# A change to a kernel

A Trainium2 kernel in Tile for eight cores. Each change is traced through the code before it is run; then its result is given, and at the end why.

## The inputs

From the reference program:

~~~python
D_MODEL = 1024
BATCH = 1
SEQ = 512
DEPTH = 2
CHUNK = 64
N_MIXERS = 2
POOL_WINDOWS = (2, 4, 8, 16)
N_POOL_GROUPS = len(POOL_WINDOWS)
POOL_GROUP_DIM = D_MODEL // N_POOL_GROUPS
CONV_WIDTH = 3
D_FF = ((8 * D_MODEL // 3 + 255) // 256) * 256
N_SUB = 3
N_MOD = 3
RMS_EPS = 1e-6
N_POOL_LAYERS = (DEPTH + 1) // 2
N_CONV_LAYERS = DEPTH // 2
DEPTH_2 = 1
D_MIX = D_MODEL
SB_HEADS = 8
SB_HEAD_DIM = 64
D_SB = SB_HEADS * SB_HEAD_DIM
D_RG = D_MIX - D_SB
RG_BLOCKS = 8
RG_BLOCK_DIM = D_RG // RG_BLOCKS
CONV_WIDTH_2 = 4
RG_C = 8.0
D_IN_PROJ = 3 * D_SB + 2 * D_RG
Q_BLOCK = 128
PEER_HEADS = 8
PEER_N_KEYS = 128
PEER_N_EXPERTS = PEER_N_KEYS * PEER_N_KEYS
PEER_D_KEY = 256
PEER_HALF = PEER_D_KEY // 2
PEER_TOPK = 16
TOKEN_CHUNK = 128
EPS = 1e-6
_drawn_inputs = setup_float32
def setup_float32(seed=0):
    out = dict(first_inputs(seed))
    for name, value in second_inputs(seed + 1).items():
        if name != "x":
            out[name + "_2"] = value
    return out
def setup_float32(seed=0):
    import zlib
    import numpy as np
    out = dict(_drawn_inputs(seed))
    spreads = {}
    factors = {'q_norm_2': 5.19,
     'k_norm_2': 5.398,
     'rg_b_a_2': 32.041,
     'rg_b_x_2': 8.0,
     'out_norm_sb_2': 9.241,
     'out_norm_rg_2': 9.088,
     'norm_ffn_2': 9.897}
    for name, (base, spread) in spreads.items():
        noise = np.random.default_rng([zlib.crc32(name.encode()), seed]).standard_normal(out[name].shape)
        drawn = base * np.exp(spread * noise) if base else spread * noise
        out[name] = __import__('jax').numpy.asarray(drawn.astype(out[name].dtype))
    for name, factor in factors.items():
        out[name] = (out[name] * factor).astype(out[name].dtype)
    return out
def setup_inputs():
    return {k: jnp.asarray(v).astype(jnp.bfloat16) for k, v in setup_float32(0).items()}
~~~

## The kernel

This version passes the check below. Parts that the changes do not touch are left out, as marked.

~~~python
import numpy as np
import concourse.bass as bass
import concourse.tile as tile
from concourse import mybir
BF = mybir.dt.bfloat16
F16 = mybir.dt.float16
F32 = mybir.dt.float32
I32 = mybir.dt.int32
U32 = mybir.dt.uint32
A = mybir.AluOpType
AF = mybir.ActivationFunctionType
AX = mybir.AxisListType
G8 = [list(range(8))]
ALL = ("core_a", "core_b", "hbm")
EPS = 1e-6
FW = (128, 128, 96)
def D(name, ap):
    pass
def input_shard_spec():
    return {
        "ffn_w_out": (None, None, ALL, None),
        "conv_w_out": (None, ALL, None),
# ... lines 23 to 30 left out
        "peer_u_2": (None, ALL, None),
        "peer_v_2": (None, ALL, None),
    }
def bc(ap, pos, shape):
    return ap.unsqueeze(pos).to_broadcast(shape)
def kernel(tc, ins, outs):
    nc = tc.nc
    out = outs[0]
    V, S, P, T, Q = nc.vector, nc.scalar, nc.gpsimd, nc.tensor, nc.sync
    pid = nc.partition_id()
    from contextlib import ExitStack
    with ExitStack() as es:
        cp = es.enter_context(tc.sbuf_pool(name="const", bufs=1))
        ps = es.enter_context(tc.psum_pool(name="ps", bufs=2))
# ... lines 45 to 50 left out
        def mm(shape=(128, 512), dt=F32, tag="mm", bufs=5):
            return ps.tile(list(shape), dt, name="ps_" + tag, tag=tag, bufs=bufs)
        def st(shape, dt=F32):
            return mm(shape, dt, tag="st", bufs=2)
        def sb(shape, dt, tag, bufs=2):
            return pools[0].tile(list(shape), dt, name=tag, tag=tag, bufs=bufs)
        def x8(shape, dt, name):
            return early.tile(list(shape), dt, name=name, tag="x8", bufs=4)
        def x4(shape, dt, name):
            return pools[0].tile(list(shape), dt, name=name, tag="x4", bufs=5)
        def one(shape, dt, name, pool=None):
            return (pool or cp).tile(list(shape), dt, name=name, tag=name, bufs=1)
        ME = mybir.EngineType
        prow = one([56, 128], BF, "prow")
        Q.dma_start(out=prow[0:8, :], in_=ins["c"][0].rearrange("(k p) -> k p", p=128))
        S.dma_start(out=prow[8:56, :], in_=ins["norm_g"][:, :, :].rearrange("l s (k p) -> (l s k) p", p=128))
        ada_t = {}
        def hold(dma, gate_):
            if gate_ is not None:
                tc.add_manual_dep(
                    dma.ins, gate_.ins.name,
                    mybir.DependencyInfo(mybir.DependencyClass.Sync, mybir.DependencyReason.DATA), reason="load window",
                )
        def load_ada(l, u, gate_=None, parts=1):
            t = wp.tile([128, 8, 384], BF, name="ada", tag="ada", bufs=3)
            n = 8 // parts
            for i in range(parts):
                hold(
                    Q.dma_start(
                        out=t[:, i * n : i * n + n, :],
# ... lines 81 to 89 left out
        for b in range(4):
            (S if b % 2 else Q).dma_start(out=xn[:, b, :], in_=xsrc[:, b, :])
        load_ada(0, 0, None, 2)
        brow = one([72, 2, 128], BF, "brow")
        S.dma_start(out=brow[:], in_=ins["ada_b"][:, :].rearrange("l (c p) -> c l p", p=128))
        win_t, wout_t = {}, {}
        def load_win(l, i, gate_=None, parts=1):
            w = wp.tile([128, 8, 2, 352], BF, name="win", tag="win", bufs=2)
            n = 8 // parts
            for j in range(parts):
                for h in range(2):
                    hold(
                        Q.dma_start(
                            out=w[:, j * n : j * n + n, h, :],
# ... lines 104 to 110 left out
        def load_wout(l, i, gate_=None):
            o = wp.tile([128, 3, 1024], BF, name="wout", tag="wout", bufs=2)
            hold(Q.dma_start(out=o[:, 0:2, :], in_=ins["ffn_w_out"][l, i, 0:256, :].rearrange("(f p) d -> p f d", p=128)), gate_)
            hold(Q.dma_start(out=o[0:96, 2, :], in_=ins["ffn_w_out"][l, i, 256:352, :]), gate_)
            wout_t[(l, i)] = o
        xo = early.tile([96, 1024], BF, name="xo", tag="xo", bufs=1)
        poolw = one([128, 4, 2, 256], BF, "poolw", wp)
        def load_first(g_):
            load_win(0, 0, g_, 2)
            for s in range(2):
                halo = (pid * 32 + 496) % 512 if s == 0 else pid * 32 + 240
                hold(Q.dma_start(out=xo[s * 48 : s * 48 + 16, :], in_=ins["x"][0, bass.ds(halo, 16), :]), g_)
                hold(Q.dma_start(out=xo[s * 48 + 16 : s * 48 + 48, :], in_=ins["x"][0, bass.ds(pid * 32 + s * 256, 32), :]), g_)
            load_wout(0, 0, g_)
            load_ada(0, 1, g_)
            load_ada(0, 2, g_)
            hold(Q.dma_start(out=poolw[:], in_=ins["pool_w"][0].rearrange("g (k p) n -> p g k n", p=128)), g_)
        inv = np.zeros((8, 2 * 4 * 32 + 1), np.float32)
        for c in range(8):
# ... lines 130 to 137 left out
        PROW = 56
# ... lines 139 to 147 left out
            def dup(r0, n, src):
                P.dma_start(
                    out=prow1[r0 : r0 + n, :].rearrange("r (h c) -> r h c", h=2), in_=src.unsqueeze(1).to_broadcast([n, 2, 64]),
                )
# ... lines 152 to 172 left out
        P.iota(posS[:], [[1, 50]], base=1, channel_multiplier=0, allow_small_or_imprecise_dtypes=True)
        prm = one([128, 109], F32, "prm")
        cond = one([128, 8], F16, "cond")
        bias = one([128, 2, 72], F32, "bias")
        def ada_mm(l, u, dst):
            p_ = st([128, 3])
            for m in range(3):
                for k in range(8):
                    T.matmul(
                        p_[:, m : m + 1], ada_t[(l, u)][:, k, m * 128 : m * 128 + 128], cond[:, k : k + 1],
                        start=k == 0, stop=k == 7,
                    )
            return V.tensor_copy(dst, p_[:])
        def xchg(dst, src, stream=None, **pat):
            with tc.collective(replica_groups=G8, shared_outs=[dst], sems=1, stream=stream) as cc:
                inc = cc.remote_dma_broadcast_einops(dst, src, remote_sem=cc.sems[0], **pat)
                cc.wait_inc(cc.sems[0], inc, acquire=[dst])
        s1, sh, gate = {}, {}, {}
        def finish_mod(l, u, raw):
# ... lines 192 to 195 left out
            g0 = 8 + (l * 3 + u) * 8
            V.scalar_tensor_tensor(a_[:], mf[:, 8:16], 1.0, prm[:, g0 : g0 + 8], A.add, A.mult)
            g_ = one([128, 8], F32, f"gt{l}{u}")
            if u == 1:
                if l == 0:
                    V.tensor_tensor(g_[:], mf[:, 16:24], prm[:, 56:64], A.mult)
                else:
                    V.tensor_copy(g_[:], mf[:, 16:24])
            else:
                V.tensor_scalar_mul(g_[:], mf[:, 16:24], 0.5)
            s1[(l, u)], sh[(l, u)], gate[(l, u)] = a_, mf[:, 0:8], g_
        RS = 0.375
        def rsqrt(dst, src, scale, shape, tag, eps=EPS, alloc=sb):
            v = alloc(shape, F32, tag + "v")
            t = alloc(shape, F32, tag + "t")
            y = alloc(shape, F32, tag + "y")
            V.tensor_scalar(v[:], src, scale, eps, A.mult, A.add)
            V.tensor_scalar(y[:].bitcast(I32), v[:].bitcast(I32), -0.5, float(0x5F3759DF), A.mult, A.add)
            V.tensor_tensor(t[:], y[:], y[:], A.mult)
            V.tensor_tensor(t[:], t[:], v[:], A.mult)
            V.scalar_tensor_tensor(t[:], t[:], -10.0 / 3.0, t[:], A.add, A.mult)
            return V.scalar_tensor_tensor(dst, t[:], 5.0, y[:], A.add, A.mult)
# ... lines 218 to 221 left out
        S.activation(cond[:], prT_ps[:, 0:8], AF.Silu)
        V.tensor_copy(prm[:, 0:56], prT_ps[:])
        ssq = one([128, 4], F32, "ssq")
        for b in range(4):
            scr = early.tile([128, 1024], BF, name="scr", tag="scr", bufs=2)
            if b % 2:
                S.activation(scr[:], xn[:, b, :], AF.Square, accum_out=ssq[:, b : b + 1])
            else:
                V.scalar_tensor_tensor(scr[:], xn[:, b, :], 1.0, xn[:, b, :], A.mult, A.mult, accum_out=ssq[:, b : b + 1])
        m0s = one([128, 3], F32, "m0s")
# ... lines 232 to 238 left out
        for b in range(4):
            if b % 2:
                V.tensor_scalar(xh[:, b, :], xn[:, b, :], rs0[:, b : b + 1], RS, A.mult, A.mult)
            else:
                V.tensor_scalar(xh[:, b, :], xn[:, b, :], rs0[:, b : b + 1], RS, A.mult, A.mult)
        bps = st([128, 2, 72], BF)
# ... lines 245 to 249 left out
        for k in range(8):
# ... lines 251 to 253 left out
            if k % 2:
                S.activation(hm0[:, k, :], tp[:], AF.Identity, scale=s1[(0, 0)][:, k : k + 1], bias=sh[(0, 0)][:, k : k + 1])
            else:
                V.tensor_scalar(hm0[:, k, :], tp[:], s1[(0, 0)][:, k : k + 1], sh[(0, 0)][:, k : k + 1], A.mult, A.add)
        xs = []
# ... lines 259 to 265 left out
        def load_conv(g_):
            for j in range(3):
                hold(
                    Q.dma_start(
                        out=convw[:, :, j, :],
                        in_=ins["conv_w_in"][0, :, bass.ds(pid * 128 + j * 1024, 128)].rearrange("(k p) n -> p k n", p=128),
                    ),
                    g_,
                )
            hold(Q.dma_start(out=convo[:], in_=ins["conv_w_out"][0]), g_)
        def load_proj(g_, js):
            for j in js:
                hold(
                    Q.dma_start(
                        out=projw[:, :, j, :],
                        in_=ins["w_in_2"][0, :, bass.ds(pid * 64 + j * 512, 64)].rearrange("(k p) n -> p k n", p=128),
                    ),
                    g_,
                )
        def load_rg(g_):
            hold(Q.dma_start(out=rgw[:, 0, :], in_=ins["rg_w_a_2"][0, 0]), g_)
            hold(Q.dma_start(out=rgw[:, 1, :], in_=ins["rg_w_x_2"][0, 0]), g_)
        def load_skn(g_):
            hold(Q.dma_start(out=skn[:], in_=ins["peer_sub_keys_2"][0, bass.ds(pid, 1)].rearrange("h t n k -> n (h t) k")), g_)
        def evac_gate(dst, src, g, n):
            LASTP[0] = S.activation(dst, src, AF.Copy, scale=g)
        XO = [xs[s][:, :, 16:48] for s in range(2)]
        ST = ["A", "B"]
        LASTP = [None]
        LASTR = [None]
        hall = [None, None]
        part = [None, None]
        def send_h(s, h):
            r = x4([128, 8, 8, 32], F16, "hall")
            xchg(r[:].rearrange("p r k j -> p r (k j)"), h[:].rearrange("p k j -> p (k j)"), ST[s], repeat="R p f -> S p R f")
            hall[s] = r
        def send_part(s, pt, w):
            r = (x8 if w > 256 else x4)([128, 8, w], F16, "recv")
            xchg(r[:], pt[:].rearrange("p r k j -> p r (k j)"), ST[s], rearrange="R p S f -> S p R f")
            part[s] = r
        def c_ffn(s, l, i, u):
            rhs = (lambda k: hm0[:, k, s * 256 : s * 256 + 256]) if (l, i) == (0, 0) else (lambda k: hall_s[:, :, k, :])
            hall_s = hall[s]
            w = win_t[(l, i)]
            g = sb([128, 3, 256], F16, "g")
            for f, fw in enumerate(FW):
                pp_ = []
                for h in range(2):
# ... lines 314 to 317 left out
                    if h == 0:
                        sl = sb([128, 256], F32, "sl")
                        S.activation(sl[0:fw, :], p_[0:fw, :], AF.Silu)
                    else:
                        V.tensor_tensor(g[0:fw, f, :], sl[0:fw, :], p_[0:fw, :], A.mult)
                    yield
            wide = (l, i) == (0, 0)
            pt = x8([128, 8, 8, 48], F16, "part48") if wide else x4([128, 8, 8, 32], F16, "part")
            if wide:
                parts48[s] = pt
            w = wout_t[(l, i)]
            for dp in range(4):
# ... lines 330 to 336 left out
                for e in range(2):
                    dk = dp * 2 + e
                    dst = pt[:, :, dk, 16:48] if wide else pt[:, :, dk, :]
                    evac_gate(dst, p_[:, e, :].rearrange("p (r j) -> p r j", j=32), gate[(l, u)][:, dk : dk + 1], dk)
                if wide and dp % 2:
                    ks = slice(dp * 2 - 2, dp * 2 + 2)
                    V.tensor_copy(pt[:, 1:8, ks, 0:16], pt[:, 0:7, ks, 32:48])
                    if s == 0:
                        V.memset(pt[:, 0, ks, 0:16], 0.0)
                    else:
                        V.tensor_copy(pt[:, 0, ks, 0:16], parts48[0][:, 7, ks, 32:48])
                if dp == 3:
                    send_part(s, pt, 384 if wide else 256)
                yield
        uu = [sb([128, 258], F16, f"u{s}", 1) for s in range(2)]
        def c_conv(s):
            hs_ = hall[s]
            ps_ = {}
            for j in (1, 2, 0):
# ... lines 356 to 361 left out
                elif j == 2:
                    if s == 0:
                        V.memset(uu[0][:, 0:2], 0.0)
                    else:
                        V.tensor_copy(uu[1][:, 0:2], uu[0][:, 256:258])
                    V.tensor_tensor(uu[s][:, 2:258], cg[:], ps_[2][:], A.mult)
                else:
                    bg = sb([128, 256], F32, "bg")
                    S.activation(bg[:], ps_[0][:], AF.Copy)
# ... lines 371 to 388 left out
        def stat(x, tw, tag):
            sq = sb([128, 8, tw], BF, "sq" + tag)
            S.activation(sq[:], x, AF.Square)
            return sq
        def norm_mod(x, tw, a_, b_, dst, tag, sq=None, alloc=sb):
            sh_ = [128, 8, tw]
            y = alloc(sh_, F32, "y" + tag)
            P.tensor_tensor(y[:], x, bc(a_, 2, sh_), A.mult)
            if sq is None:
                sq = stat(x, tw, tag)
            p_ = st([128, tw])
            for k in range(8):
                T.matmul(p_[:], onesb[:], sq[:, k, :], start=k == 0, stop=k == 7)
            r = alloc([128, tw], F32, "rstd" + tag)
            rsqrt(r[:], p_[:], 1.0 / 1024, [128, tw], "rn" + tag, alloc=alloc)
            if b_ is None:
                return V.scalar_tensor_tensor(dst, y[:], RS, bc(r[:], 1, sh_), A.mult, A.mult)
            V.scalar_tensor_tensor(y[:], y[:], RS, bc(r[:], 1, sh_), A.mult, A.mult)
            return V.tensor_tensor(dst, y[:], bc(b_, 2, sh_), A.add)
        def reduce_(s, x, n, loads):
            p_ = st([128, 8, n // 8])
            for r in range(8):
                T.matmul(p_[:].rearrange("p k j -> p (k j)"), idf[:], part[s][:, r, :], start=r == 0, stop=r == 7)
            g_ = V.tensor_tensor(x, p_[:], x, A.add)
            LASTR[0] = g_
            for f in loads:
                f(g_)
        parts48 = [None, None]
        def h_pool(s, loads=()):
            x = xs[s]
            reduce_(s, x[:], 384, loads)
            sq = stat(x[:], 48, "p")
            yield
            h = sb([128, 8, 48], F16, "hp")
            norm_mod(x[:], 48, s1[(0, 1)][:], sh[(0, 1)], h[:], "p", sq)
            if s == 0:
                V.tensor_scalar_mul(h[:, :, 0:16], h[:, :, 0:16], invt[:, 256:257])
            c2 = sb([128, 8, 48], F16, "c2", 1)
            V.tensor_tensor(c2[:, 2:8, 1:48], h[:, 2:8, 1:48], h[:, 2:8, 0:47], A.add)
            c4_ = sb([128, 8, 48], F16, "c4", 2)
            V.tensor_tensor(c4_[:, 2:8, 3:48], c2[:, 2:8, 3:48], c2[:, 2:8, 1:46], A.add)
            yield
            p_ = st([128, 8, 32])
            q_ = mm([128, 8, 32])
            for g in range(4):
                for o in range(2):
                    for k in range(2):
                        T.matmul(
                            q_[:, g * 2 + o, :], poolw[:, g, k, o * 128 : o * 128 + 128], h[:, g * 2 + k, 16:48],
                            start=k == 0, stop=k == 1,
                        )
            mx = sb([128, 8, 32], F32, "mx")
            V.tensor_tensor(mx[:], q_[:], bc(gate[(0, 1)][:], 2, [128, 8, 32]), A.mult)
            V.tensor_tensor(XO[s], XO[s], mx[:], A.subtract)
            for g, sft in enumerate(((0, 1), (0,), (0, 4), (0, 4, 8, 12))):
                for o in range(2):
                    for k in range(2):
                        for n, j in enumerate(sft):
                            src = h if g == 0 else c4_
                            T.matmul(
                                p_[:, g * 2 + o, :], poolw[:, g, k, o * 128 : o * 128 + 128], src[:, g * 2 + k, 16 - j : 48 - j],
                                start=k == 0 and n == 0, stop=k == 1 and n == len(sft) - 1,
                            )
            V.tensor_tensor(mx[:], p_[:], ivg[:, s], A.mult)
            V.tensor_tensor(XO[s], XO[s], mx[:], A.add)
            sq = stat(XO[s], 32, "a")
            yield
            hn = sb([128, 8, 32], F16, "hown")
            g_ = norm_mod(XO[s], 32, s1[(0, 2)][:], sh[(0, 2)], hn[:], "a", sq)
            send_h(s, hn)
            if s == 0:
                load_ada(1, 2, g_)
                load_conv(g_)
            else:
                load_wout(1, 0, g_)
            yield
        def h_norm(s, l, u, loads=(), after=()):
            reduce_(s, XO[s], 256, loads)
            sq = stat(XO[s], 32, "a")
            yield
            hn = sb([128, 8, 32], F16, "hown")
            g_ = norm_mod(XO[s], 32, s1[(l, u)][:], sh[(l, u)], hn[:], "a", sq)
            send_h(s, hn)
            for f in after:
                f(g_)
            yield
        LASTH = [None]
        def h_last(s, loads=()):
            reduce_(s, XO[s], 256, loads)
            sq = stat(XO[s], 32, "a")
            yield
            xo1 = x1[:, :, s * 32 : s * 32 + 32]
            norm_mod(XO[s], 32, prm[:, 64:72], None, xo1, "a", sq)
            sq = stat(xo1, 32, "a")
            yield
            hn = sb([128, 8, 32], F16, "hown")
            LASTH[0] = norm_mod(xo1, 32, prm[:, 72:80], None, hn[:], "a", sq)
            send_h(s, hn)
            yield
        def weave(comp, *events):
            events = sorted(events, key=lambda e: e[0])
            n = 0
            for _ in comp:
                n += 1
                while events and events[0][0] <= n:
                    for f in events.pop(0)[1:]:
                        f() if callable(f) else next(f)
            for e in events:
                for f in e[1:]:
                    f() if callable(f) else next(f)
        def warm(n):
            w_ = ps.tile([128, 512], F32, name="warm", tag="warm", bufs=1)
            for _ in range(n):
                T.matmul(w_[:], onesb[:], hm0w[:], start=True, stop=True)
        def step(gen, n=1):
            for _ in range(n):
                next(gen)
        mods = {}
        def mods_send(name, subs):
            ms = one([128, 3 * len(subs)], F32, name + "s")
            mr = one([128, 8, 3 * len(subs)], F32, name + "r")
            for n, (l, u) in enumerate(subs):
                ada_mm(l, u, ms[:, n * 3 : n * 3 + 3])
            xchg(mr[:], ms[:], "M", repeat="R p m -> S p R m")
            mods[name] = (mr, subs)
        def mods_done(name):
            mr, subs = mods[name]
            for n, (l, u) in enumerate(subs):
                finish_mod(l, u, mr[:, :, n * 3 : n * 3 + 3])
        def own_x():
            for q in range(2):
                xp = st([128, 4, 96], BF)
                for k in range(4):
                    T.transpose(xp[:, k, :], xo[:, (q * 4 + k) * 128 : (q * 4 + k) * 128 + 128], idb[0:96, 0:96])
                for s in range(2):
                    V.tensor_copy(xs[s][:, q * 4 : q * 4 + 4, :], xp[:, :, s * 48 : s * 48 + 48])
        def params():
            prT2 = st([128, 53], BF)
            T.transpose(prT2[:], prow1[:], idb[0:53, 0:53])
            V.tensor_copy(prm[:, 56:109], prT2[:])
        ivg = one([128, 2, 8, 32], F32, "ivg", early)
        def mods_pool():
            mods_done("mA")
            for s in range(2):
                iv = invt[:, s * 128 : s * 128 + 128].rearrange("p (g j) -> p g j", g=4)
                V.tensor_tensor(
                    ivg[:, s].rearrange("p (g o) j -> p g o j", o=2), bc(iv, 2, [128, 4, 2, 32]),
                    bc(gate[(0, 1)][:].rearrange("p (g o) -> p g o", o=2), 3, [128, 4, 2, 32]), A.mult,
                )
        diag3 = one([128, 3, 128], F16, "diag3")
        def diags():
            for j in range(3):
                V.tensor_scalar_mul(diag3[:, j, :], idf[:], prm[:, 96 + j : 97 + j])
        c4 = one([128, 2], F32, "c4")
        lam = one([128, 4], F32, "lam")
        def softplus():
            S.preload_act_table_set("natural_log_exp_and_others")
            S.activation(lam[:, 0:1], prm[:, 106:107], AF.Abs)
            S.activation(lam[:, 1:2], lam[:, 0:1], AF.Exp, scale=-1.0)
            S.activation(lam[:, 2:3], lam[:, 1:2], AF.Ln, bias=1.0)
            S.preload_act_table_set("silu_and_others")
            V.tensor_scalar(lam[:, 3:4], prm[:, 106:107], -1.0, 0.0, A.mult, A.max)
            V.tensor_tensor(lam[:, 0:1], lam[:, 3:4], lam[:, 2:3], A.add)
            V.tensor_scalar_mul(c4[:, 0:1], lam[:, 0:1], 4.0)
            V.tensor_scalar_mul(c4[:, 1:2], lam[:, 0:1], -4.0)
        x1 = one([128, 8, 64], F32, "x1")
        pA = h_pool(0, [lambda g: load_ada(1, 1, g)])
        pB = h_pool(1)
        weave(c_ffn(0, 0, 0, 0), (2, params), (4, own_x), (7, lambda: mods_send("mA", [(0, 1), (0, 2)])))
        g0 = LASTP[0]
        load_win(0, 1, g0, 2)
        load_wout(0, 1, g0)
        load_ada(1, 0, g0)
        weave(c_ffn(1, 0, 0, 0), (1, mods_pool), (4, pA), (6, pA))
        step(pA)
        warm(6)
        step(pB)
        step(pA)
        warm(4)
        step(pB)
        warm(4)
        diags()
# ... lines 571 to 573 left out
        def mt(shape, dt, name, bufs=1):
            return mixw.tile(list(shape), dt, name=name, tag=name, bufs=bufs)
        hqa = mt([128, 2, 8, 8, 32], F16, "hqa")
        hq = mt([128, 2, 8, 32], F16, "hq")
        vh = mt([128, 4, 64], F16, "vh")
        qT = mt([64, 512], F16, "qT")
        kT = mt([64, 512], F16, "kT")
        xr = mt([64, 515], F16, "xr")
        o_all = mt([128, 512], F16, "o_all")
        hst = mt([64, 2, 256], F32, "hst")
        diag4 = one([64, 4, 64], F16, "diag4")
        hb = one([128, 2], F32, "hb")
# ... lines 586 to 589 left out
        def load_wout2(g_, hh):
            for c2 in range(2):
                hold(
                    Q.dma_start(
                        out=wout2[hh * 64 : hh * 64 + 64, c2 * 4 : c2 * 4 + 4, :],
                        in_=ins["w_out_2"][0, hh * 512 + c2 * 256 : hh * 512 + c2 * 256 + 256, :].rearrange("(c p) d -> p c d", p=64),
                    ),
                    g_,
                )
        def mix_consts():
            V.tensor_scalar(mneg[:], iota_i[:], iota_p[:, 0:1], -1e30, A.is_ge, A.mult)
            V.memset(blk[:], 0.0)
            V.memset(blk[0:64, 0:64], 1.0)
            V.memset(blk[64:128, 64:128], 1.0)
            V.memset(xr[:, 0:3], 0.0)
            V.tensor_scalar_mul(hb[:], prm[:, 104:106], 0.5)
            for j in range(4):
                V.tensor_scalar_mul(diag4[:, j, :], idf[0:64, 0:64], prm[0:64, 99 + j : 100 + j])
            V.tensor_scalar_mul(qn8[0:64], prm[0:64, 107:108], 0.125 * RS)
            V.tensor_scalar_mul(qn8[64:128], prm[64:128, 108:109], RS)
        def mixer(s):
            h2 = hall[s]
            tk = slice(s * 256, s * 256 + 256)
            W = [64, 256]
            h2c = mt([128, 8, 256], F16, "h2c")
# ... lines 615 to 636 left out
            rk = mt([128, 256], F32, "rk")
            rsqrt(rk[:], pst[:], 1.0 / 64, [128, 256], "rk", alloc=lambda a, b, c: mt(a, b, c + "_"))
            V.scalar_tensor_tensor(qT[:, tk], pq[0:64, :], qn8[0:64, 0:1], rk[0:64, :], A.mult, A.mult)
            V.scalar_tensor_tensor(kT[:, tk], pq[64:128, :], qn8[64:128, 0:1], rk[64:128, :], A.mult, A.mult)
            xch = mt(W, F16, "xch")
            S.activation(xch[:], xcp[:], AF.Identity, bias=prm[0:64, 103:104])
            S.activation(vh[:, s * 2 : s * 2 + 2, :], pv[:], AF.Copy)
            yield
# ... lines 645 to 662 left out
            P.tensor_tensor(ig[:], ig[:], xch[:], A.mult)
            es_ = mt(W, F32, "l1")
            y_ = mt(W, F32, "l2")
            yield
            oms, pps = {}, {}
            for qb in (s * 2 + 1, s * 2):
                n = (qb + 1) * 128
                z = mm([128, 512])
                T.matmul(z[:, 0:n], qT[:, qb * 128 : qb * 128 + 128], kT[:, 0:n], start=True, stop=False, skip_group_check=True)
                T.matmul(z[:, n - 128 : n], idb[:], mneg[:], start=False, stop=True, skip_group_check=True)
                om = mt([128, 513], F32, "om", 2)
                S.activation(om[:, 0:n], z[:, 0:n], AF.Tanh, scale=0.5)
                oms[qb] = om
            gt = ga
            S.activation(gt[:], ga[:], AF.Tanh, scale=0.7978845608028654)
            V.scalar_tensor_tensor(t2[:], qa[:], 1.0, t2[:], A.add, A.mult)
            V.tensor_scalar(y_[:].bitcast(I32), t2[:].bitcast(I32), -0.5, float(0x5F3759DF), A.mult, A.add)
            V.tensor_tensor(es_[:], y_[:], y_[:], A.mult)
            V.tensor_tensor(es_[:], es_[:], t2[:], A.mult)
            yield
            for qb in (s * 2 + 1, s * 2):
                n = (qb + 1) * 128
                pp_ = oms[qb]
                V.memset(pp_[:, n : n + 1], 1.0)
                V.tensor_scalar(pp_[:, 0:n], pp_[:, 0:n], -0.5, 0.5, A.mult, A.add)
                V.tensor_tensor_scan(pp_[:, 0:n][:, ::-1], pp_[:, 0:n][:, ::-1], pp_[:, 0:n][:, ::-1], 1.0, A.mult, A.bypass)
                wh = mt([128, 512], F16, "wh", 2)
                V.tensor_tensor(wh[:, 0:n], pp_[:, 1 : n + 1], pp_[:, 0:n], A.subtract)
                pps[qb] = wh
            P.tensor_tensor(gt[:], gt[:], gx[:], A.mult)
            P.tensor_tensor(gt[:], gt[:], gx[:], A.add)
            V.scalar_tensor_tensor(es_[:], es_[:], -10.0 / 3.0, es_[:], A.add, A.mult)
            V.scalar_tensor_tensor(es_[:], es_[:], 5.0, y_[:], A.add, A.mult)
            V.tensor_tensor(es_[:], es_[:], t2[:], A.mult)
            V.scalar_tensor_tensor(es_[:], es_[:], 0.5 * RS, ig[:], A.mult, A.mult)
            yield
            wTs = {}
            for qb in (s * 2 + 1, s * 2):
                tp = mm([128, 512], F16)
                for kb in range(qb + 1):
                    T.transpose(tp[:, kb * 128 : kb * 128 + 128], pps[qb][:, kb * 128 : kb * 128 + 128], idf[:])
                wTs[qb] = mt([128, 512], F16, "wT", 2)
                S.activation(wTs[qb][:, 0 : (qb + 1) * 128], tp[:, 0 : (qb + 1) * 128], AF.Copy)
            yield
            for qb in (s * 2 + 1, s * 2):
                op = st([64, 128])
                for kb in range(qb + 1):
                    T.matmul(op[:], vh[:, kb, :], wTs[qb][:, kb * 128 : kb * 128 + 128], start=kb == 0, stop=kb == qb)
                S.activation(o_all[0:64, qb * 128 : qb * 128 + 128], op[:], AF.Copy)
            init = 0.0 if s == 0 else hst[:, 0, 255:256]
            V.tensor_tensor_scan(hst[:, s, :], ea[:], es_[:], init, A.mult, A.add)
            V.scalar_tensor_tensor(o_all[64:128, tk], hst[:, s, :], 0.5, gt[:], A.mult, A.mult)
            mr = mt([128, 8, 32], F16, "mixs", 2)
            xchg(mr[:], o_all[:, tk].rearrange("p (S j) -> p S j", j=32), ST[s], rearrange="R p S j -> S p R j")
            yield
            SH = [128, 8, 32]
            sqm = mt(SH, BF, "sqm")
            S.activation(sqm[:], mr[:], AF.Square)
            ym = mt(SH, F32, "ym")
            P.tensor_tensor(ym[:], mr[:], bc(prm[:, 88:96], 2, SH), A.mult)
            p_ = st([128, 32])
            for k in range(8):
                T.matmul(p_[:], blk[:], sqm[:, k, :], start=k == 0, stop=k == 7)
            rm = mt([128, 32], F32, "rm")
            rsqrt(rm[:], p_[:], 1.0 / 512, [128, 32], "rm", alloc=lambda a, b, c: mt(a, b, c + "_"))
            mixh = mt(SH, F16, "mixh")
            V.scalar_tensor_tensor(mixh[:], ym[:], RS, bc(rm[:], 1, SH), A.mult, A.mult)
            yield
            p_ = st(SH)
            for dk in range(8):
                for c in range(8):
                    T.matmul(p_[:, dk, :], wout2[:, c, dk * 128 : dk * 128 + 128], mixh[:, c, :], start=c == 0, stop=c == 7)
            xo1 = x1[:, :, s * 32 : s * 32 + 32]
            V.tensor_tensor(xo1, p_[:], xo1, A.add)
            sq = mt(SH, BF, "sqm")
            S.activation(sq[:], xo1, AF.Square)
            yield
            norm_mod(xo1, 32, prm[:, 80:88], None, hq[:, s], "q", sq, alloc=lambda a, b, c: mt(a, b, c + "_"))
            xchg(
                hqa[:, s].rearrange("p r k j -> p r (k j)"), hq[:, s].rearrange("p k j -> p (k j)"), ST[s], repeat="R p f -> S p R f",
            )
            yield
        a1 = h_norm(0, 1, 0, [lambda g: load_win(1, 0, g, 2)])
        weave(
            c_ffn(0, 0, 1, 2), (1, pB), (3, pB), (5, lambda: mods_send("mB", [(1, 0)])), (9, lambda: mods_done("mB")),
        )
        weave(c_ffn(1, 0, 1, 2), (4, a1), (6, a1), (7, lambda: mods_send("mC", [(1, 1), (1, 2)])))
        mods_done("mC")
        b1 = h_norm(1, 1, 0, (), [lambda g: load_wout(1, 1, g)])
        a2 = h_norm(0, 1, 1, [lambda g: load_win(1, 1, g, 2)])
        weave(c_ffn(0, 1, 0, 0), (4, b1), (6, b1))
        weave(c_ffn(1, 1, 0, 0), (4, a2), (6, a2))
        b2 = h_norm(1, 1, 1, [lambda g: load_proj(g, (0, 1, 2, 3, 4))])
        a3 = h_norm(0, 1, 2, [load_rg, load_skn])
        weave(c_conv(0), (3, b2), (4, b2))
        warm(16)
        weave(c_conv(1), (3, a3), (4, a3))
        warm(10)
        b3 = h_norm(1, 1, 2, [lambda g: load_wout2(g, 0)])
        a4 = h_last(0)
        weave(c_ffn(0, 1, 1, 2), (2, b3), (4, b3))
        weave(c_ffn(1, 1, 1, 2), (1, mix_consts), (4, a4), (6, a4), (9, a4))
        es2.close()
        peer1 = es.enter_context(tc.sbuf_pool(name="peer1", bufs=1))
        wq = peer1.tile([128, 8, 256], BF, name="wq")
        def w8(shape, dt, name):
            return peer1.tile(list(shape), dt, name=name, tag="w8", bufs=4)
        def uv(shape, name):
            return peer1.tile(list(shape), BF, name=name, tag="uv", bufs=19)
        uT, vt = {}, {}
        P2 = {}
        def pt_(shape, dt, name, bufs=1):
            return P2["pool"].tile(list(shape), dt, name=name, tag=name, bufs=bufs)
        un4 = [w8([128, 4, 1024], BF, "un") for _ in range(4)]
        def load_un(g_, js):
            for j in js:
                hold(Q.dma_start(out=un4[j // 4][:, j % 4, :], in_=ins["peer_u_2"][0, j * 128 : j * 128 + 128, :]), g_)
        def load_wq(g_):
            hold(
                Q.dma_start(
                    out=wq[:], in_=ins["peer_w_query_2"][0, :, bass.ds(pid, 1), :].rearrange("(k p) h n -> p k (h n)", p=128),
                ),
                g_,
            )
        skT = peer1.tile([128, 2, 128], BF, name="skT")
        def sk_trans():
            tp = st([128, 2, 128], BF)
            for j in range(2):
                T.transpose(tp[:, j, :], skn[:, j, :], idb[:])
            V.tensor_copy(skT[:], tp[:])
        def topk(s):
# ... lines 794 to 834 left out
            SEG = [(0, 16, 0), (1, 8, 16), (2, 5, 24), (3, 4, 29), (4, 3, 33)]
# ... lines 836 to 843 left out
            SC = [128, 2, 50]
# ... lines 845 to 896 left out
            V.tensor_scalar(dec[:, 1, :], exi[:, 1, :], 16383, 7, A.bitwise_and, A.logical_shift_right)
            V.tensor_single_scalar(dec[:, 2, :], exi[:, 1, :], 127, A.bitwise_and)
            dcf = pt_([128, 3, 32], F16, "dcf")
            V.tensor_scalar_mul(dcf[:, 0, :], dec[:, 0, :], 1.0 / 131071)
            V.tensor_copy(dcf[:, 1:3, :], dec[:, 1:3, :])
            tp = st([16, 3, 256], F16)
            for n in range(3):
                for b in range(2):
                    T.transpose(tp[:, n, b * 128 : b * 128 + 128], dcf[:, n, b * 16 : b * 16 + 16], idf[:])
            pr16 = pt_([16, 3, 256], F16, "pr16")
            V.tensor_copy(pr16[:], tp[:])
            prh = pt_([128, 3, 32], F16, "prh")
            xchg(prh[:], pr16[:], ST[s], rearrange="R k n (S t) -> S (R k) n t")
            yield
            Gs = pt_([128, 8, 16, 32], F16, "Gs")
            Gv = Gs[:].rearrange("p s i t -> p (s i) t")
            OH = [128, 128, 8]
            ohs = {}
            def onehots(c8):
                ob = pt_(OH, F16, "ob", 2)
                oa = pt_(OH, F16, "oa", 2)
                col = slice(c8 * 8, c8 * 8 + 8)
                V.tensor_tensor(oa[:], iota8[:], bc(prh[:, 1, col], 1, OH), A.is_equal)
                (P if c8 % 2 else V).tensor_tensor(oa[:], oa[:], bc(prh[:, 0, col], 1, OH), A.mult)
                V.tensor_tensor(ob[:], iota8[:], bc(prh[:, 2, col], 1, OH), A.is_equal)
                ohs[c8] = (oa, ob)
            yield
            onehots(0)
            for c8 in range(4):
                yield
                if c8 < 3:
                    onehots(c8 + 1)
                oa, ob = ohs[c8]
                for t4 in range(2):
                    yield
                    gp = mm([128, 4, 128])
                    for q in range(4):
                        T.matmul(gp[:, q, :], ob[:, :, t4 * 4 + q], oa[:, :, t4 * 4 + q], start=True, stop=True)
                    t0 = c8 * 8 + t4 * 4
                    S.activation(Gv[:, :, t0 : t0 + 4], gp[:].rearrange("p t i -> p i t"), AF.Copy)
            Gr[s] = w8([128, 8, 16, 32], F16, "Gr")
            xchg(
                Gr[s][:].rearrange("p r i t -> p r (i t)"), Gs[:].rearrange("p s i t -> p s (i t)"), ST[s], rearrange="R p S f -> S p R f",
            )
            yield
        Gr = [None, None]
        def u_trans(i):
            tp = mm([128, 8, 128], BF)
            for k in range(8):
                T.transpose(tp[:, k, :], un4[i // 4][:, i % 4, k * 128 : k * 128 + 128], idb[:])
            uT[i] = uv([128, 8, 128], "uT")
            if i not in (1, 2, 3):
                S.activation(uT[i][:], tp[:], AF.Copy)
            else:
                V.tensor_copy(uT[i][:], tp[:])
        def u_act(i, s):
            p_ = mm([128, 256])
            for k in range(8):
                T.matmul(p_[:], uT[i][:, k, :], hqa[:, s, :, k, :], start=k == 0, stop=k == 7)
            S.activation(act[:, i, s * 256 : s * 256 + 256], p_[:], AF.Gelu_apprx_tanh)
        def gmul(s):
            for q in range(4):
                a_ = act[:, q * 4 : q * 4 + 4, s * 256 : s * 256 + 256].rearrange("p i (r t) -> p i r t", t=32)
                (V if q else P).tensor_tensor(a_, a_, Gr[s][:, :, q * 4 : q * 4 + 4, :].rearrange("p r i t -> p i r t"), A.mult)
        yrs = {}
        def v_phase(s):
            for hf in range(2):
                yp = w8([128, 8, 4, 32], F16, "yp")
                for d4 in range(4):
                    dk = hf * 4 + d4
                    p_ = mm([128, 256])
                    for n, i in enumerate((4, 5, 6, 7, 8, 9, 10, 11, 12, 13, 14, 15, 0, 1, 2, 3)):
                        T.matmul(
                            p_[:], vt[i][:, dk * 128 : dk * 128 + 128], act[:, i, s * 256 : s * 256 + 256], start=n == 0, stop=n == 15,
                        )
                    (V.tensor_copy if d4 % 2 else S.copy)(yp[:, :, d4, :], p_[:].rearrange("p (r t) -> p r t", t=32))
                    if d4 == 3:
                        yrs[s, hf] = w8([128, 8, 128], F16, "yr")
                        xchg(
                            yrs[s, hf][:], yp[:].rearrange("p s k t -> p s (k t)"), ST[(s * 2 + hf) % 2], rearrange="R p S f -> S p R f",
                        )
                    yield
        def final(s, hf):
            sm = mm([128, 4, 32])
            for r in range(8):
                T.matmul(sm[:].rearrange("p k t -> p (k t)"), idf[:], yrs[s, hf][:, r, :], start=r == 0, stop=r == 7)
            yb = pt_([128, 4, 32], BF, "yb", 2)
            V.tensor_tensor(yb[:], sm[:], x1[:, hf * 4 : hf * 4 + 4, s * 32 : s * 32 + 32], A.add)
            yo = pt_([128, 128], BF, "yo", 2)
            fo = mm([128, 128], BF)
            for q in range(4):
                T.transpose(fo[q * 32 : q * 32 + 32, :], yb[:, q, :], idb[:], tile_position=(0, q * 32))
            V.tensor_copy(yo[:], fo[:])
            fin = w8([128, 8, 128], BF, "fin")
            xchg(fin[:], yo[:], ST[(s * 2 + hf) % 2], repeat="R p f -> S p R f")
            for q in range(4):
                d0 = (hf * 4 + q) * 128
                (Q if q % 2 else S).dma_start(
                    out=out[0, s * 256 : s * 256 + 256, d0 : d0 + 128].rearrange("(r j) d -> j r d", j=32),
                    in_=fin[q * 32 : q * 32 + 32, :, :],
                )
        def fill(gen, n):
            for _ in range(n):
                next(gen, None)
        b4 = h_last(1, [lambda g: load_wout2(g, 1)])
        mA, mB = mixer(0), mixer(1)
        S.preload_act_table_set("exp_and_others")
        load_un(LASTH[0], range(4))
        warm(6)
        step(mA, 3)
        step(b4)
        load_un(LASTR[0], range(4, 10))
        step(mA, 2)
        u_trans(0)
        step(mA, 2)
        step(b4)
        u_trans(1)
        step(b4)
        load_wq(LASTH[0])
        load_un(LASTH[0], range(10, 16))
        es1.close()
        P2["pool"] = es.enter_context(tc.sbuf_pool(name="peer2", bufs=1))
        act = pt_([128, 16, 512], F16, "act")
        iota8 = pt_([128, 128, 8], F16, "iota8")
        P.tensor_copy(iota8[:], bc(iota_i[:], 2, [128, 128, 8]))
        sk_trans()
        u_trans(2)
        step(mA)
        warm(2)
        step(mA)
        u_trans(3)
        step(mA)
        step(mB, 3)
        S.preload_act_table_set("gelu_apprx_tanh_and_others")
        u_trans(4)
        tA, tB = topk(0), topk(1)
        fill(tA, 2)
        step(mB)
        fill(tA, 1)
        step(mB)
        def uA(a, b):
            for i in range(a, b):
                u_act(i, 0)
        uA(0, 1)
        step(mB)
        u_trans(5)
        uA(1, 2)
        step(mB)
        fill(tA, 2)
        u_trans(6)
        u_trans(7)
        uA(2, 4)
        step(mB)
        fill(tA, 1)
        u_trans(8)
        uA(4, 5)
        step(mB)
        fill(tA, 2)
        u_trans(9)
        uA(5, 6)
        step(mB)
        fill(tA, 1)
        u_trans(10)
        uA(6, 7)
        fill(tA, 1)
        u_trans(11)
        uA(7, 8)
        u_trans(12)
        uA(8, 9)
        fill(tA, 2)
        u_trans(13)
        u_trans(14)
        uA(9, 12)
        fill(tB, 2)
        fill(tA, 1)
        u_trans(15)
        uA(12, 13)
        fill(tB, 1)
        uA(13, 16)
        fill(tA, 1)
        for i in range(16):
            u_act(i, 1)
            vt[i] = uv([128, 1024], "vt")
            Q.dma_start(out=vt[i][:], in_=ins["peer_v_2"][0, i * 128 : i * 128 + 128, :])
            fill(tA, 1)
            if i < 13:
                fill(tB, 1)
        fill(tA, 40)
        vA, vB = v_phase(0), v_phase(1)
        gmul(0)
        step(vA, 2)
        for _ in range(6):
            fill(tB, 3)
            step(vA)
        fill(tB, 40)
        gmul(1)
        step(vB, 2)
        final(0, 0)
        step(vB, 2)
        final(0, 1)
        step(vB, 4)
        final(1, 0)
        warm(6)
        final(1, 1)
        man.close()
~~~

## The check

Each version is built for the chip and then run in the instruction-level simulator with its race detector on. The run must end, and the outputs must be finite and agree with the reference within bounds. A version can fail by a data race, a semaphore race, a deadlock, NaN or inf, wrong values, a read of memory that it has not written, or a refusal by the build. The simulator fills memory that was never written with NaN and refuses most reads of bytes that still belong to an earlier tile. Tile gives a tile its slot at its first write; tiles of one tag take their slots in the order in which the code first writes them, while other ready work may be reordered; a deadlock over slots is found when the kernel is built. The race detector takes semaphore waits and drains, with what follows from them, as order. Queue order serves between TensorE's matmuls and transposes, except in the row-tile case below; on another engine it does not order a compute instruction's write after an earlier compute instruction's read, whatever the distance. It also counts as data races, when nothing orders them, two engines on one PSUM bank and 32-partition quadrant, reads included; two matmuls from different row tiles of one tiling mode into one bank and quadrant; and two Pool instructions in which different Q7 cores both read or both write the same 16 partitions, the cores being counted from each operand's start partition. A wait on an engine's compute instruction covers its earlier compute instructions. Most reads of SBUF or PSUM bytes last written under another tensor's name are refused, padding included.

## Change 1, to the kernel above

~~~diff
--- before.py
+++ after.py
@@ -472,7 +472,7 @@
             for f in after:
                 f(g_)
             yield
-        LASTH = [None]
+        LASTH, LASTQ, LASTO = [None], [None], [None]
         def h_last(s, loads=()):
             reduce_(s, XO[s], 256, loads)
             sq = stat(XO[s], 32, "a")
@@ -711,7 +711,7 @@
                 S.activation(o_all[0:64, qb * 128 : qb * 128 + 128], op[:], AF.Copy)
             init = 0.0 if s == 0 else hst[:, 0, 255:256]
             V.tensor_tensor_scan(hst[:, s, :], ea[:], es_[:], init, A.mult, A.add)
-            V.scalar_tensor_tensor(o_all[64:128, tk], hst[:, s, :], 0.5, gt[:], A.mult, A.mult)
+            LASTO[0] = V.scalar_tensor_tensor(o_all[64:128, tk], hst[:, s, :], 0.5, gt[:], A.mult, A.mult)
             mr = mt([128, 8, 32], F16, "mixs", 2)
             xchg(mr[:], o_all[:, tk].rearrange("p (S j) -> p S j", j=32), ST[s], rearrange="R p S j -> S p R j")
             yield
@@ -737,7 +737,7 @@
             sq = mt(SH, BF, "sqm")
             S.activation(sq[:], xo1, AF.Square)
             yield
-            norm_mod(xo1, 32, prm[:, 80:88], None, hq[:, s], "q", sq, alloc=lambda a, b, c: mt(a, b, c + "_"))
+            LASTQ[0] = norm_mod(xo1, 32, prm[:, 80:88], None, hq[:, s], "q", sq, alloc=lambda a, b, c: mt(a, b, c + "_"))
             xchg(
                 hqa[:, s].rearrange("p r k j -> p r (k j)"), hq[:, s].rearrange("p k j -> p (k j)"), ST[s], repeat="R p f -> S p R f",
             )
@@ -945,7 +945,7 @@
             for k in range(8):
                 T.transpose(tp[:, k, :], un4[i // 4][:, i % 4, k * 128 : k * 128 + 128], idb[:])
             uT[i] = uv([128, 8, 128], "uT")
-            if i not in (1, 2, 3):
+            if i != 3:
                 S.activation(uT[i][:], tp[:], AF.Copy)
             else:
                 V.tensor_copy(uT[i][:], tp[:])
@@ -1005,81 +1005,83 @@
         warm(6)
         step(mA, 3)
         step(b4)
-        load_un(LASTR[0], range(4, 10))
+        load_un(LASTR[0], range(4, 8))
         step(mA, 2)
         u_trans(0)
         step(mA, 2)
+        load_un(LASTO[0], range(8, 13))
         step(b4)
         u_trans(1)
+        sk_trans()
+        u_trans(2)
         step(b4)
         load_wq(LASTH[0])
-        load_un(LASTH[0], range(10, 16))
+        load_un(LASTH[0], range(13, 16))
         es1.close()
         P2["pool"] = es.enter_context(tc.sbuf_pool(name="peer2", bufs=1))
         act = pt_([128, 16, 512], F16, "act")
         iota8 = pt_([128, 128, 8], F16, "iota8")
         P.tensor_copy(iota8[:], bc(iota_i[:], 2, [128, 128, 8]))
-        sk_trans()
-        u_trans(2)
         step(mA)
         warm(2)
         step(mA)
         u_trans(3)
         step(mA)
         step(mB, 3)
-        S.preload_act_table_set("gelu_apprx_tanh_and_others")
-        u_trans(4)
         tA, tB = topk(0), topk(1)
         fill(tA, 2)
         step(mB)
+        S.preload_act_table_set("gelu_apprx_tanh_and_others")
         fill(tA, 1)
         step(mB)
         def uA(a, b):
             for i in range(a, b):
                 u_act(i, 0)
-        uA(0, 1)
+        u_trans(4)
+        uA(0, 2)
         step(mB)
         u_trans(5)
-        uA(1, 2)
+        uA(2, 3)
         step(mB)
-        fill(tA, 2)
+        fill(tA, 3)
+        uA(3, 4)
         u_trans(6)
-        u_trans(7)
-        uA(2, 4)
-        step(mB)
-        fill(tA, 1)
-        u_trans(8)
         uA(4, 5)
         step(mB)
         fill(tA, 2)
-        u_trans(9)
+        u_trans(7)
         uA(5, 6)
         step(mB)
+        u_trans(8)
+        uA(6, 7)
+        step(mB)
         fill(tA, 1)
+        u_trans(9)
         u_trans(10)
-        uA(6, 7)
+        uA(7, 9)
         fill(tA, 1)
         u_trans(11)
-        uA(7, 8)
+        uA(9, 10)
+        fill(tA, 2)
+        fill(tB, 2)
         u_trans(12)
-        uA(8, 9)
-        fill(tA, 2)
         u_trans(13)
+        uA(10, 12)
+        fill(tB, 1)
         u_trans(14)
-        uA(9, 12)
-        fill(tB, 2)
         fill(tA, 1)
         u_trans(15)
-        uA(12, 13)
-        fill(tB, 1)
-        uA(13, 16)
         fill(tA, 1)
+        uA(12, 16)
         for i in range(16):
             u_act(i, 1)
             vt[i] = uv([128, 1024], "vt")
-            Q.dma_start(out=vt[i][:], in_=ins["peer_v_2"][0, i * 128 : i * 128 + 128, :])
-            fill(tA, 1)
-            if i < 13:
+            hold(
+                Q.dma_start(out=vt[i][:], in_=ins["peer_v_2"][0, i * 128 : i * 128 + 128, :]),
+                LASTQ[0] if i < 3 else None,
+            )
+            fill(tA, 2 - i % 2)
+            if i < 9 or i > 10:
                 fill(tB, 1)
         fill(tA, 40)
         vA, vB = v_phase(0), v_phase(1)
~~~

### Trace

1. The diff in order.
 - `LASTH, LASTQ, LASTO = [None], [None], [None]`: two new Python cells, no memory.
 - `LASTO[0] = V.scalar_tensor_tensor(o_all[64:128, tk] ...)` and `LASTQ[0] = norm_mod(... hq[:, s] ...)`: handles kept, instructions unchanged.
 - `u_trans`: copies for i = 1, 2 move from VectorE to ScalarE (tag "mm" in PSUM, tag "uv" in SBUF).
 - `load_un`: ranges 4-8 (LASTR), 8-13 (LASTO), 13-16 (LASTH), tag "w8", two tiles split differently between gates.
 - `sk_trans()` and `u_trans(2)` move before `es1.close()` (tags "st", "mm", `skT`, "uv").
 - The gelu table preload moves later.
 - The interleave of `u_trans`, `uA`, `mB`, `tA` and `tB` changes.
 - The first three `vt` loads gain a gate. The loop advances `tA` by 2 or 1 and skips `tB` at i = 9, 10.

2. Can a handle be None or not an instruction? `norm_mod` with `b_ is None` returns its last `V.scalar_tensor_tensor`, so LASTQ holds an instruction. `hold` skips None anyway. In the mixer the printed yields number nine; ten steps of `mA` through bare `next` need ten, so one yield lies in the left-out lines, ahead of the scores. The `mixs` exchange then ends stage 7. `step(mA, 3)`, `step(mA, 2)`, `step(mA, 2)` reach 7, so LASTO is set just before `load_un(LASTO[0], range(8, 13))`. Were it unset, only the gate would be lost, not data.

3. Could a new gate close a cycle? The SP queue gets 4-7 behind LASTR, 8-12 behind LASTO of mA, then wq and 13-15 behind LASTH. LASTO of mA depends on mixer A's work, traced earlier, and nothing there reads `un4` rows 8 and up. For `vt[0..2]` LASTQ is mB's stage 10. mB steps: 3, then seven single ones (after `fill(tA, 2)`, `fill(tA, 1)`, `uA(0, 2)`, `uA(2, 3)`, `uA(4, 5)`, `uA(5, 6)`, `uA(6, 7)`): 10, all before the loop. Each gate points backwards, so there is no cycle.

4. Do the un rows all arrive before being read? The ranges 0-3, 4-7, 8-12, 13-15 cover 16. Row 12 is the first write of `un4[3]`, row 8 of `un4[2]`; first writes keep the order 0, 1, 2, 3 in the four w8 slots. `u_trans(2)` reads `un4[0][:, 2]`, loaded by `load_un(LASTH[0], range(4))`. `u_trans(12)` to `u_trans(15)` come well after the last load. Closed.

5. ScalarE for i = 1, 2: `S.activation(uT[i][:], tp[:], AF.Copy)` reads a bf16 PSUM tile and writes SBUF. The Trainium skill's PSUM page lets ScalarE read any dtype at element alignment; the narrow-write limit concerns PSUM outputs only. The bank [128, 8, 128] bf16 is 2048 bytes, one bank. Legal.

6. Does the move ahead of `es1.close()` touch memory that is not ready? `skT` and "uv" are in `peer1`, open since before `b4`. `skn` was read after the close in the earlier order, so it likely lives outside es1. The st tile of `sk_trans` is released by its `V.tensor_copy`. Around it `b4` is between stages: `norm_mod` opens and consumes its own st tile inside one stage. mA sits at the end of stage 7, whose `op` tiles are copied out. No PSUM tile is visibly held, so two st slots suffice. `peer2` still opens after the last `step(b4)`.

7. Does each `u_act` find its `uT`? New sequence: T0-T4, A0-1, T5, A2, A3, T6, A4, T7, A5, T8, A6, T9, T10, A7-8, T11, A9, T12, T13, A10-11, T14, T15, A12-15. Every A index trails its T, and act rows 0..15 are each written once for s = 0. `hqa[:, 0]` is written at mA stage 10, ahead of topk. For s = 1, all ten mB steps precede `u_act(i, 1)`.

8. uv slots: sixteen uT plus `vt[0..2]` make 19. `vt[3]` takes the slot of `uT[0]`, whose last reader `u_act(0, 1)` is traced three trips earlier; `vt[15]` takes `uT[12]`, read at trip 12. Closed. `v_phase` reads every vt after the loop.

9. Can `tB` overtake `tA` on a single-slot tag? New counts: tA 2, 3, 6, 8, 9, 10, 12, then tB 2 and 3, tA 13, 14. Trip 0 gives tA 16, tB 4; trip 1: 17, 5; trip 8: 28, 12; trips 9 and 10: 29 and 31 with tB at 12; trip 15: 38, 17. The old run had tB 3 at tA 13; now it is at tA 12, a distance of 9 instead of 10.

10. Test against the printed tail. Let a be the stage that sends `prh`. `onehots(3)`, its last read, is in stage a+9, so a distance of 9 is enough for tB's stage a. `Gs` is first written at a+4 and last read by the exchange at a+14, needing 10. By then tB is past stage 3 and the distance is at least 12 before each tB step in the loop, growing to 21 or more unless tA has ended. Both close. Stage 3 of topk is in left-out lines, so no fault can be read from it.

11. PSUM mm slots across the new interleave: visible mixer stages 4-10 consume z and tp inside their stage; `ga` and `gx` are Pool operands, thus SBUF. `u_trans` and `u_act` release at once. In the printed tail of topk gp is likewise local. Earlier topk stages are left out.

12. w8 after the un tiles: Gr[0] follows `un4[0]`, free after T3. During vA the live tiles are at most Gr[1], yr00, yp01, yr01: four. `gmul(1)` then frees Gr[1] before vB. tB enters at 17 instead of 16, so Gr[1] comes at most slightly sooner in that sequence; no wait points forward. `fill(tA, 40)` and `fill(tB, 40)` still drain both generators before their `gmul`.

13. Activation tables: the gelu preload now follows mB's stage 4 with its Tanh. The skill's activation page puts tanh in `exp_and_others`, preloaded before. The preload still precedes A0, the first gelu use. The skill also says the back end places a load before any activation that needs one, so values hold.

14. Weighing: every new gate is backward, and slot reuse and data order close where printed. The riskiest change is tB's stage 3 running ahead of tA's stage 13 on shared single-slot tags; the printed single-slot tiles `prh` and `Gs` close with room, the early ones are not shown. The other new access, `sk_trans` ahead of `es1.close()`, closes on `skT = peer1.tile(...)`. The forecast is that the version passes.

Verdict before the run: it passes the check (chance of passing: 85 in 100).

### Result

The version passed the check.

## Why change 1 passed

A near version deadlocked:

~~~text
concourse.bass_interp.DeadlockException: Deadlock detected!
Tile Gs_3608 (needed by I-3672, InstActivation from kernel.py::936) is waiting for a slot of tag 'Gs' (without tag= or offset=, a tile's tag is its name) of pool 'peer2' (bufs=1); all of that tag's slots are held by Gs_3330.
Tile ps_mm_3709 (needed by I-3710, InstMatmult from kernel.py::934) is waiting for a slot of tag 'mm' of pool 'ps' (bufs=5); all of that tag's slots are held by ps_mm_3667, ps_mm_3673, ps_mm_3685, ps_mm_3691, ps_mm_3697.
[cut]
~~~

From that version to this one:

~~~diff
--- before.py
+++ after.py
@@ -1072,5 +1072,4 @@
         fill(tA, 1)
         u_trans(15)
-        fill(tB, 3)
         fill(tA, 1)
         uA(12, 16)
@@ -1082,6 +1081,6 @@
                 LASTQ[0] if i < 3 else None,
             )
-            fill(tA, 1)
-            if i < 13:
+            fill(tA, 2 - i % 2)
+            if i < 9 or i > 10:
                 fill(tB, 1)
         fill(tA, 40)
~~~

The tight place is the single-slot tag `Gs`, shared by `topk(0)` and `topk(1)`. Call a the stage that sends `prh`. `Gs` is first written in stage a+4, at `S.activation(Gv[...])`, and last read by the exchange in stage a+14. So after any `tB` step that reaches a+4, `tA` must be at least 10 stages ahead.

Here the loop starts at `tA` 14, `tB` 3. `fill(tA, 2 - i % 2)` makes the first trip 16 against 4, a lead of 12. The lead never falls below 12 until `tA` has ended; by count of calls the loop ends at 38 against 17.

The near version had `fill(tB, 3)` before the loop, then one step of each: 15 against 7, a lead of 8. `tB`'s activation I-3672 needs `Gs_3608` while `tA`'s `Gs_3330` still lacks later stages. The instruction spacing makes `ps_mm_3709` likely `tA`'s last `gp`. It finds all five `mm` slots held, likely by products queued at or behind that activation.

The deciding rule: slots of a tag go in code order, as the stated check says, and a slot is freed only after its tile's last access; where `tc.manual_schedule` fixes an engine's order, an instruction that waits for the slot holds up everything written after it on its engine, the holder's remaining work too. Dropping `fill(tB, 3)` alone gives a lead of 11 (not run); the faster `tA` adds margin.

On a chip. No chip run of this version is shown, and a pass in the simulator leaves that open.

The trace in hindsight. The forecast was right. Step 10 decided it: it derived that `Gs` needs a distance of 10 and that 9 is enough for `prh`, and step 9's counts give 12 or more in the loop. Before the loop the distance is 9 at its smallest, still enough for `prh`. Step 2's hidden mixer yield is inferred from ten steps of `mA` against nine printed yields. Steps 9, 10 and 11 left the early `topk` tiles open because their lines are left out; the pass settles that stage 3 ahead of stage 13 closes no slot cycle, and step 14 ranked that as the riskiest place, above the `Gs` lead that the near version broke.

To carry over. When the interleave of two generators sharing a one-slot tag changes, count the stages from the tile's first write to its last read, and check the leader's lead after every step of the follower.
